# A change to a kernel

A Trainium2 kernel in raw Bass. Each change is traced through the code before it is run; then its result is given, and at the end why.

## The inputs

From the reference program:

~~~python
D_MODEL = 1024
BATCH = 1
SEQ = 2048
DEPTH = 1
CTX_LEN = 256
GRID_W = 64
CONV_WIDTH = 512
HGRN_WIDTH = 512
MIX_WIDTH = CONV_WIDTH + HGRN_WIDTH
HGRN_HEAD_DIM = 128
HGRN_HEADS = HGRN_WIDTH // HGRN_HEAD_DIM
CONV_K = 31
CONV_PAD = (CONV_K - 1) // 2
CHUNK = 64
N_EXPERTS = 16
EXPERT_FF = D_MODEL
CAPACITY_FACTOR = 2
N_MOD = 6
EPS = 1e-6
OFF_CONV_A = 0
OFF_CONV_B = OFF_CONV_A + CONV_WIDTH
OFF_Q = OFF_CONV_B + CONV_WIDTH
OFF_I = OFF_Q + HGRN_WIDTH
OFF_FF = OFF_I + HGRN_WIDTH
OFF_FB = OFF_FF + HGRN_WIDTH
OFF_G = OFF_FB + HGRN_WIDTH
IN_COLS = OFF_G + HGRN_WIDTH
kernel_name = 'hymba_conformer_hgrn2_ecmoe_dit'
_drawn_inputs = setup_inputs
def setup_inputs(seed: int = 0) -> dict:
    key = jax.random.key(seed)
    ks = jax.random.split(key, 21)
    f32 = jnp.float32
    def nrm(k, shape, scale):
        return jax.random.normal(k, shape, f32) * scale
    return {
        'x': nrm(ks[0], (BATCH, SEQ, D_MODEL), 1.0),
        'c': nrm(ks[1], (BATCH, D_MODEL), 1.0),
        'ctx': nrm(ks[2], (BATCH, CTX_LEN, D_MODEL), 1.0),
        'c_ctx': nrm(ks[3], (D_MODEL,), 1.0),
        'ada_w': nrm(ks[4], (DEPTH, D_MODEL, N_MOD * D_MODEL), D_MODEL ** -0.5),
        'ada_b': nrm(ks[5], (DEPTH, N_MOD * D_MODEL), 0.02),
        'norm1_g': 1.0 + nrm(ks[6], (DEPTH, D_MODEL), 0.02),
        'w_in': nrm(ks[7], (DEPTH, D_MODEL, IN_COLS), D_MODEL ** -0.5),
        'conv_taps': nrm(ks[8], (DEPTH, CONV_K, CONV_WIDTH), CONV_K ** -0.5),
        'conv_bias': nrm(ks[9], (DEPTH, CONV_WIDTH), 0.02),
        'conv_ln_g': 1.0 + nrm(ks[10], (DEPTH, CONV_WIDTH), 0.02),
        'conv_ln_b': nrm(ks[11], (DEPTH, CONV_WIDTH), 0.02),
        'hgrn_lb_logits': nrm(ks[12], (DEPTH + 1, 2, HGRN_WIDTH), 0.5),
        'hgrn_norm_g': 1.0 + nrm(ks[13], (DEPTH, HGRN_WIDTH), 0.02),
        'w_out': nrm(ks[14], (DEPTH, MIX_WIDTH, D_MODEL), MIX_WIDTH ** -0.5),
        'norm2_g': 1.0 + nrm(ks[15], (DEPTH, D_MODEL), 0.02),
        'router_w': nrm(ks[16], (DEPTH, D_MODEL, N_EXPERTS), D_MODEL ** -0.5),
        'w_gate': nrm(ks[17], (DEPTH, N_EXPERTS, D_MODEL, EXPERT_FF), D_MODEL ** -0.5),
        'w_up': nrm(ks[18], (DEPTH, N_EXPERTS, D_MODEL, EXPERT_FF), D_MODEL ** -0.5),
        'w_down': nrm(ks[19], (DEPTH, N_EXPERTS, EXPERT_FF, D_MODEL), EXPERT_FF ** -0.5),
        'final_g': 1.0 + nrm(ks[20], (D_MODEL,), 0.02),
    }
def setup_inputs(seed=0):
    import zlib
    import numpy as np
    out = dict(_drawn_inputs(seed))
    spreads = {}
    factors = {'ctx': 6.908,
     'c_ctx': 5.569,
     'norm1_g': 2.703,
     'conv_bias': 16.882,
     'conv_ln_g': 34.736,
     'conv_ln_b': 38.463,
     'hgrn_norm_g': 13.742,
     'final_g': 8.747,
     'norm2_g': 8.0}
    for name, (base, spread) in spreads.items():
        noise = np.random.default_rng([zlib.crc32(name.encode()), seed]).standard_normal(out[name].shape)
        drawn = base * np.exp(spread * noise) if base else spread * noise
        out[name] = __import__('jax').numpy.asarray(drawn.astype(out[name].dtype))
    for name, factor in factors.items():
        out[name] = (out[name] * factor).astype(out[name].dtype)
    return out
~~~

## The kernel

This version passes the check below. Parts that the changes do not touch are left out, as marked.

~~~python
from contextlib import ExitStack
import concourse.bass as bass
from concourse import mybir
F32 = mybir.dt.float32
BF16 = mybir.dt.bfloat16
I32 = mybir.dt.int32
U32 = mybir.dt.uint32
ACT = mybir.ActivationFunctionType
ALU = mybir.AluOpType
AX = mybir.AxisListType
P = 128
D = 1024
KD = D // P
# ... lines 14 to 16 left out
SEG = 512
# ... lines 18 to 25 left out
CH = 32
# ... lines 27 to 32 left out
class Mem:
    def __init__(self, nc, ctx, side=None):
        self.nc, self.ctx, self.side = nc, ctx, side
    def sb(self, name, shape, dt=F32):
        return self.ctx.enter_context(self.nc.sbuf_tensor(name, shape, dt, side=self.side))
    def ps(self, name, shape, dt=F32):
        return self.ctx.enter_context(self.nc.psum_tensor(name, shape, dt))
    def sem(self, name):
        return self.nc.alloc_semaphore(name)
# ... lines 42 to 57 left out
def modulate_stage(nc, K, I, scr, CW_):
    NCH = 4
    LATER = (4, 5)
    groups = [(0, 2)] + [(2 + 4 * s, 4) for s in range(NSEG)]
    NQ = len(groups) * KD
    with nc.cleanup_on_exit(), ExitStack() as ctx:
# ... lines 64 to 66 left out
        cmix = m.sb("cmix", [P, KD, CH])
        gsel = m.sb("gsel", [P, 2])
        big = m.sb("big", [P, NCH, KD, SEG])
        xc = CW_.first[:].rearrange("p a s k n -> p (a s k n)").bitcast(F32).rearrange("p (n d) -> p n d", d=D)
        xg1 = m.sb("xg1", [P, 4, D])
        modrow = m.sb("modrow", [P, 2 * D])
        adab = modrow[0:1].rearrange("p (n e) -> p n e", e=SEG)
        modc = m.sb("modc", [P, 2 * KD, 2])
        n1c = m.sb("n1c", [P, KD])
        A1 = m.sb("A1", [P, KD, 2])
        junk = m.sb("junk", [P, D], BF16)
        ss = m.sb("ss", [P, 5, 4])
        rstd = m.sb("rstd", [P, 5, 4])
        hf = m.sb("hf", [P, 4, SEG])
        pm = K["pab"]
        pt = [K["pout"][i // 2][:, i % 2] for i in range(4)]
        csil = m.sb("csil", [P, 2, KD])
        adab2 = m.sb("adab2", [1, 2, SEG])
        c_in, col_in, adab_in, ada_in, x_in = (m.sem("c_in"), m.sem("col_in"), m.sem("adab_in"), m.sems("ada_in", NCH + 2),
# ... lines 86 to 91 stand in the diff
        ada_v = I["ada_w"][0].rearrange("(p k) e -> p k e", k=KD)
        def rows_of(g):
            if g < 2:
                return (xc, xg1[:])[g]
            return big[:, g - 2].rearrange("p k e -> p (k e)").rearrange("p (n d) -> p n d", d=D)
        def later(n):
            if n == 4:
                return big[:, 3]
            return xg1[:].rearrange("p n d -> p (n d)").rearrange("p (k e) -> p k e", e=SEG)
        def on_dve(q):
            return q % 2 == 1
        def wait_lo(engine, q):
# ... lines 104 to 107 left out
        def lo(engine, q):
            g, k = divmod(q, KD)
            t0, n = groups[g]
# ... lines 111 to 113 left out
        with nc.Block() as block:
            @block.sync
            def _(sp):
                def load_rows(g):
                    t0, n = groups[g]
                    src = I["ctx"][0] if g == 0 else I["x"][0, (t0 - 2) * P:(t0 - 2 + n) * P, :]
                    if g >= 2:
                        sp.wait_ge(mod_ps, g - 1)
# ... lines 122 to 126 left out
                for g in range(2, len(groups)):
                    load_rows(g)
                    if g < 4:
                        CW_.load(sp, g - 2)
                for n in LATER:
                    if n == 4:
                        sp.wait_ge(mod_ps, NCH)
                    else:
                        sp.wait_ge(tp_ps, 2 * KD)
                    sp.dma_start(later(n), ada_v[:, :, n * SEG:(n + 1) * SEG]).then_inc(ada_in[n], 16)
                for s in range(2, 4):
# ... lines 138 to 144 stand in the diff
                with nc.allow_non_contiguous_dma(reason="1024 single norm weights into columns"):
                    pool.dma_start(n1c[:], I["norm1_g"][0].rearrange("(k p) -> p k", p=P)).then_inc(col_in, 16)
                for q in range(NQ):
                    if not on_dve(q):
                        pool.wait_ge(hi_ok, q + 1)
                        lo(nc.gpsimd, q)
                    if q in (KD + 4, KD + 6):
                        w = (q - KD - 4) // 2
                        pool.wait_ge(CW_.hi_ok, w + 1)
                        CW_.low(nc.gpsimd, w, CW_.first[:, 0, w], CW_.first[:, 1, w])
            @block.scalar
            def _(act):
# ... lines 157 to 159 left out
                act.dma_start(adab2[:], I["ada_b"][:, 4 * SEG:6 * SEG].rearrange("a (n e) -> a n e", e=SEG)).then_inc(adab_in, 16)
                act.wait_ge(c_in, 32)
                nc.scalar.activation(cth[:], cc[:], ACT.Tanh, scale=0.5).then_inc(c_th, 1)
                def square(g, j):
                    t0, n = groups[g]
# ... lines 165 to 170 left out
                    if j == n - 1:
                        act.wait_ge(ss_ok, t0 + n)
                        act.wait_ge(K["const_ok"], K["n_const"])
                        nc.scalar.activation(ss[:, g, 0:n], ss[:, g, 0:n], ACT.Sqrt, bias=K["eps"][:, 0:1],
                                             scale=1.0 / D).then_inc(std_ok, 1)
                for g in range(2):
                    for j in range(groups[g][1]):
                        square(g, j)
                act.wait_ge(a1_ok, 1)
                for g, (t0, n) in enumerate(groups):
                    s = 0 if g else 1
                    for k in range(KD):
                        q = g * KD + k
                        act.wait_ge(tp_ps, q + 1)
                        if q >= 4:
                            wait_lo(act, q - 4)
                        nc.scalar.activation(hf[:, q % 4, 0:n * P], pt[q % 4][:, 0:n * P], ACT.Identity,
                                             bias=modc[:, k, s:s + 1], scale=A1[:, k, s:s + 1]).then_inc(hf_ok, 1)
                        if g == 0 and k >= KD - 4:
                            square(2, k - (KD - 4))
                        if k >= KD - 4 and 1 <= g < len(groups) - 2:
                            square(g + 2, k - (KD - 4))
                        if g == 1 and k in (2, 4):
# ... lines 194 to 199 stand in the diff
                nc.vector.scalar_tensor_tensor(csil[:], cth[:], 1.0, cc[:], ALU.add, ALU.mult).then_inc(c_sil, 1)
                dve.wait_ge(c_sil, 1)
                nc.vector.tensor_scalar(K["sil"][:], csil[:, 0, :], 0.5, None, ALU.mult).then_inc(c_mix, 1)
                for s in range(2):
                    nc.vector.tensor_scalar(cmix[:, :, 16 * s:16 * s + 16],
                                            csil[:, s, :].unsqueeze(2).broadcast_to([P, KD, 16]), 0.5, None,
                                            ALU.mult).then_inc(c_mix, 1)
                dve.wait_ge(K["const_ok"], K["n_const"])
                nc.vector.tensor_reduce(gsel[:], K["ident"][:].rearrange("p (g s e) -> p s e g", g=4, s=2)[:, :, 0, :], AX.X, ALU.add)\
                    .then_inc(c_mix, 1)
                def mod_out(n):
                    dve.wait_ge(mod_ps, n + 1)
                    nc.vector.tensor_copy(modrow[:, n * SEG:(n + 1) * SEG], pm[n][:]).then_inc(mod_sb, 1)
                def inverse(g):
                    n = groups[g][1]
# ... lines 215 to 217 left out
                def normed(g, j):
                    row = rows_of(g)[:, j, :]
                    nc.vector.tensor_scalar(row, row, rstd[:, g, j:j + 1], None, ALU.mult).then_inc(xn_ok, 1)
# ... lines 221 to 224 left out
                for g in range(2):
                    inverse(g)
                    for j in range(groups[g][1]):
# ... lines 228 to 238 left out
                dve.wait_ge(a1_ok, 1)
                for g, (t0, n) in enumerate(groups):
                    s = 0 if g else 1
                    for k in range(KD):
                        q = g * KD + k
                        dve.wait_ge(hf_ok, q + 1)
                        nc.vector.tensor_copy(K["hhi"][:, k, t0 * P:(t0 + n) * P], hf[:, q % 4, 0:n * P]).then_inc(hi_ok, 1)
                        if on_dve(q):
                            dve.wait_ge(hi_ok, q + 1)
                            lo(nc.vector, q)
                        if k < 4 and 1 <= g < len(groups) - 1:
# ... lines 250 to 260 stand in the diff
                pe.wait_ge(c_mix, 4)
                pe.wait_ge(adab_in, 32)
                for n in range(NCH):
                    nc.tensor.matmul(pm[n][0:CH], K["ones"][0:1, 0:CH], adab[0:1, n, :], start=True, stop=False,
                                     skip_group_check=True)
                def column_groups(n):
                    pe.wait_ge(ada_in[n], 16)
                    for k in range(KD):
                        j = k % 4
                        last = nc.tensor.matmul(pm[n][j * CH:(j + 1) * CH], cmix[:, k, :], big[:, n, k, :],
                                                start=(0 < k < 4), stop=(k >= 4), skip_group_check=True)
                    last.then_inc(mod_ps, 1)
                def columns(q):
                    pe.wait_ge(mod_sb, q + 1)
                    for a in range(4):
                        j = 4 * q + a
# ... lines 277 to 282 stand in the diff
                    if r == 0:
                        pe.wait_ge(CW_.lo_ok, 2)
                        pe.wait_ge(hi_ok, (n + 2) * KD)
                        pe.wait_ge(lod_ok, (n + 2) * KD // 2)
                        pe.wait_ge(lop_ok, (n + 2) * KD // 2)
                        pe.wait_ge(mod_sb, ab + 1 if n == 0 else 5 + ab)
                    t0 = TC + n * SEG
                    w = CW_.first[:, part // 2, ab, k, :]
                    x = K["hlo" if part == 1 else "hhi"][:, k, t0:t0 + SEG]
                    ins = nc.tensor.matmul(K["pab"][2 * n + ab][:], w, x, start=(r == 0), stop=(r == 3 * KD - 1))
                    if mm == 6 * KD - 1:
                        ins.then_inc(CW_.ab_ps, 1)
# ... lines 295 to 300 left out
                for g, (t0, n) in enumerate(groups):
                    tiles += n
                    pe.wait_ge(xn_ok, tiles)
                    for k in range(KD):
                        q = g * KD + k
                        if q >= 4:
                            pe.wait_ge(hf_ok, q - 3)
                        else:
                            pe.wait_ge(modc_sb, q + 1)
                        for j in range(n):
                            last = nc.tensor.transpose(pt[q % 4][:, j * P:(j + 1) * P],
                                                       rows_of(g)[:, j, k * P:(k + 1) * P], K["ident"][:])
                        last.then_inc(tp_ps, 1)
# ... lines 314 to 333 stand in the diff
    SLAB += [(COL_I + h * P, 4 + h) for h in range(HEADS)]
    SLAB += [(COL_A + 2 * P, 0), (COL_B + 2 * P, 1), (COL_A + 3 * P, 2), (COL_B + 3 * P, 3)]
    SLAB += [(COL_Q + h * P, h) for h in range(HEADS)] + [(COL_G + h * P, 4 + h) for h in range(HEADS)]
# ... lines 337 to 344 stand in the diff
    def low(self, engine, s, hi, out):
        engine.tensor_tensor(out, self.st[:, s % 4], hi, ALU.subtract).then_inc(self.lo_ok, 1)
    def load(self, sp, s):
        col = self.SLAB[s][0]
        sp.dma_start(self.st[:, s % 4], self.src[:, :, col:col + P]).then_inc(self.loaded[s % 4], 16)
class GateWeights:
    def __init__(self, m, I, st):
        self.src = I["w_in"][0].rearrange("(k p) n -> p k n", p=P)
        self.st = st[:, 0:2]
        self.hi = st[:, 2].rearrange("p k n -> p (k n)").bitcast(BF16).rearrange("p (d k n) -> p d k n", d=2, k=KD)
        self.lo = st[:, 3].rearrange("p k n -> p (k n)").bitcast(BF16).rearrange("p (d k n) -> p d k n", d=2, k=KD)
        self.loaded, self.hi_ok, self.lo_ok = m.sems("hw_in", 2), m.sem("hw_hi"), m.sem("hw_lo")
# ... lines 357 to 365 left out
def conv_stage(nc, K, I, scr, CW_, GW_):
    SLAB = CW_.SLAB
# ... lines 368 to 375 left out
        if n >= 1:
            KIND.insert(first + 1, ("mod", n - 1))
        LN_JOBS.append(range(first, first + WITH_LN + (n >= 1)))
    KIND.insert(-1, ("mod", NSEG - 1))
    REST = range(LN_JOBS[-1][-1] + 1, len(KIND))
    JOBS = len(KIND)
    MOD_JOB = [j for j in range(JOBS) if KIND[j][0] == "mod"]
    NB = 3
    EH = SEG // 2
    with nc.cleanup_on_exit(), ExitStack() as ctx:
        m = Mem(nc, ctx)
        wst = CW_.st
# ... lines 388 to 394 stand in the diff
        cb = m.sb("cb", [P, NCT])
        lg = m.sb("lg", [P, 2, NCT])
        sq = m.sb("sq", [P, NCT, SEG])
        rs = m.sb("rs", [P, SEG])
        y = m.sb("y", [P, 2, SEG])
        tl = m.sb("tl", [P, 2, SEG])
        mh = m.sb("mh", [P, 2, SEG], BF16)
        ml = m.sb("ml", [P, 2, SEG], BF16)
        ada = u[:].rearrange("p a t -> p (a t)").rearrange("p (s k e) -> p s k e", s=2, k=KD)
        msum = m.sb("msum", [P, SEG])
        adab = m.sb("adab", [NSEG, SEG])
        pa, pb = K["pab"][0::2], K["pab"][1::2]
        pmu, pva = pa, pb
        pjob = [K["pout"][i // 2][:, i % 2] for i in range(4)]
        job_ps, job_ok, job_out = m.sem("job_ps"), m.sem("job_ok"), m.sems("job_out", NB)
        gt_ok, gj_ok = m.sem("cgt_ok"), m.sem("cgj_ok")
        late_out = m.sems("late_out", NB)
# ... lines 412 to 418 stand in the diff
        y_ok, yh_ok, t_ok, o_ok, mh_ok, ml_ok = (m.sem("y_ok"), m.sem("yh_ok"), m.sem("t_ok"), m.sem("o_ok"),
                                                 m.sem("mh_ok"), m.sem("ml_ok"))
        m_out = m.sems("m_out", 2)
        ada_v = I["ada_w"][0].rearrange("(p k) e -> p k e", k=KD)
        LATE = range(JOBS - 3, JOBS)
        def high(w):
            return CW_.first[:, 0, w] if w < 2 else whi[:, w - 2]
        def low(w):
            return CW_.first[:, 1, w] if w < 2 else wlo[:, w - 2]
        def gates(j):
            return sum(KIND[i][0] == "g" for i in range(j + 1))
# ... lines 430 to 434 left out
        def to_store(j):
            what, r = KIND[j]
            if what == "v":
                return scr["v"][:, :, r, :].rearrange("h p d -> p h d"), jb[:, j % NB].rearrange("p (h d) -> p h d", h=HEADS)
            if what == "mod":
                return scr["modrows"][2 + r:3 + r, :], jb[0:1, j % NB]
            return scr[what][r // NSEG, :, r % NSEG * SEG:(r % NSEG + 1) * SEG], jb[:, j % NB]
        with nc.Block() as block:
            @block.sync
            def _(sp):
                for s in range(4, len(SLAB)):
                    sp.wait_ge(w_lo, s - 3)
                    CW_.load(sp, s)
# ... lines 448 to 450 left out
                sp.wait_ge(tap_ok, NCT * TAPS)
# ... lines 452 to 456 left out
                for n in range(NSEG):
                    for c in range(NCT):
# ... lines 459 to 464 left out
                        for part, buf in ((0, mh), (1, ml)):
                            dst = scr["mixed"][4 * n:4 * n + 4, :, part, c, :]
# ... lines 467 to 497 left out
            def _(act):
                def w_split(s):
                    act.wait_ge(w_in[s % 4], 16 * (s // 4 + 1))
                    if 8 <= s < 12:
                        act.wait_ge(ab_ps, NSEG * ((s - 8) // 2 + 1))
                    elif 12 <= s < 16:
                        act.wait_ge(ab_ps, NSEG * NCT)
                    elif s >= 16:
                        act.wait_ge(job_ps, JV)
                    CW_.high(nc, s, high(SLAB[s][1]))
                def job(j):
                    act.wait_ge(job_ps, j + 1)
                    if j >= NB:
                        act.wait_ge(job_out[j % NB], 16 * (j // NB))
                    if KIND[j][0] == "g":
                        nc.scalar.activation(jb[:, j % NB], pjob[j % 4], ACT.Tanh, scale=0.5).then_inc(gt_ok, 1)
                        return
                    rows = slice(0, 1) if KIND[j][0] == "mod" else slice(0, P)
                    nc.scalar.activation(jb[rows, j % NB], pjob[j % 4][rows], ACT.Copy).then_inc(job_ok, 1)
                for c in range(NCT):
                    for n in range(NSEG):
                        q = c * NSEG + n
# ... lines 520 to 526 stand in the diff
                        else:
                            job(q - NSEG)
                    if c < 2:
                        w_split(8 + 2 * c)
                        w_split(9 + 2 * c)
                for j in range(WITH_U, WITH_U + WITH_TAPS):
                    job(j)
                    for s in {WITH_U: (12, 13, 14, 15), JV: (16, 17, 18, 19)}.get(j, ()):
                        w_split(s)
                def squares(n):
                    for c in range(NCT):
                        act.wait_ge(xc_ok, n * NCT + c + 1)
# ... lines 539 to 541 left out
                nc.scalar.activation(GW_.lbd[:], GW_.lbd[:], ACT.Tanh, scale=0.5).then_inc(GW_.lb_ok, 1)
                squares(0)
                for n in range(NSEG):
# ... lines 545 to 550 left out
                    nc.scalar.activation(rs[:], rs[:], ACT.Exp, scale=-0.5).then_inc(rs_ok, 1)
# ... lines 552 to 564 left out
                    for c in range(NCT):
# ... lines 566 to 570 left out
                        nc.scalar.activation(y[:, q % 2], sl, ACT.Identity, bias=lg[:, 1, c:c + 1],
                                             scale=lg[:, 0, c:c + 1]).then_inc(yh_ok, 1)
                        act.wait_ge(yh_ok, q + 1)
                        nc.scalar.activation(tl[:, q % 2], y[:, q % 2], ACT.Tanh).then_inc(t_ok, 1)
# ... lines 575 to 584 left out
            def _(dve):
                def w_split(s):
                    dve.wait_ge(w_hi, s + 1)
                    w = SLAB[s][1]
                    CW_.low(nc.vector, s, high(w), low(w))
                def gated(c, n):
                    q = c * NSEG + n
                    dve.wait_ge(b_th, q + 1)
                    nc.vector.scalar_tensor_tensor(u[:, c % 2, n * SEG:(n + 1) * SEG], th[:, q % 2], 1.0, pa[q % 2][:],
                                                   ALU.add, ALU.mult).then_inc(u_ok, 1)
# ... lines 595 to 607 left out
                for c in range(NCT):
                    dve.wait_ge(u_ok, NSEG * (c + 1))
                    dve.wait_ge(par_ok, 2)
                    acc, up = co[:, c, :], u[:, c % 2, :]
                    nc.vector.tensor_scalar(acc, up, taps[:, c, PAD:PAD + 1], cb[:, c:c + 1], ALU.mult, ALU.add)\
                        .then_inc(tap_ok, 1)
                    steps += 1
                    a3, u3 = acc.rearrange("p (r w) -> p r w", w=GW), up.rearrange("p (r w) -> p r w", w=GW)
                    for k in range(TAPS):
# ... lines 617 to 625 left out
                        dve.wait_ge(tap_ok, steps)
                        nc.vector.scalar_tensor_tensor(o, i, taps[:, c, k:k + 1], o, ALU.mult, ALU.add).then_inc(tap_ok, 1)
# ... lines 628 to 638 left out
                dve.wait_ge(tap_ok, steps)
                def channel_sum(n):
# ... lines 641 to 643 left out
                    nc.vector.tensor_tensor(th[:], x[:, 0:2], x[:, 2:4], ALU.add).then_inc(sx_ok, 1)
                    dve.wait_ge(sx_ok, 2 * n + 1)
                    nc.vector.tensor_tensor(th[:, 0], th[:, 0], th[:, 1], ALU.add).then_inc(sx_ok, 1)
# ... lines 647 to 656 left out
                def modulation(e):
# ... lines 658 to 662 left out
                    nc.vector.tensor_scalar(out, ada[:, h, 0, :], K["sil"][:, 0:1], None, ALU.mult).then_inc(ada_ok, 1)
                    for k in range(1, KD):
                        dve.wait_ge(ada_ok, e * KD + k)
                        nc.vector.scalar_tensor_tensor(out, ada[:, h, k, :], K["sil"][:, k:k + 1], out, ALU.mult, ALU.add)\
# ... lines 667 to 722 left out
            def _(pe):
                def job(j):
# ... lines 725 to 733 left out
                    elif what == "mod":
                        pe.wait_ge(adab_in, 16)
                        pe.wait_ge(ada_ok, 2 * KD * (r + 1))
                        nc.tensor.matmul(bank[0:1, :], K["ones"][:, 0:1], msum[:], start=True, stop=False)
# ... lines 738 to 746 left out
                for c in range(NCT):
                    pe.wait_ge(w_lo, (2, 4, 10, 12)[c])
                    for n in range(2 if c == 0 else 0, NSEG):
                        q = c * NSEG + n
                        if q >= 2:
                            pe.wait_ge(u_ok, q - 1)
                        t0 = TC + n * SEG
                        for s, bank in ((2 * c % 4, pa), (2 * c % 4 + 1, pb)):
# ... lines 755 to 757 left out
                        last.then_inc(ab_ps, 1)
# ... lines 759 to 762 left out
                def mean(n):
# ... lines 764 to 766 left out
                    nc.tensor.matmul(pmu[n % 2][:], K["mean_cw"][:], th[:, 0], start=True, stop=True).then_inc(mu_ps, 1)
# ... lines 768 to 785 left out
def heads_stage(nc, K, I, scr, GW_):
# ... lines 787 to 789 left out
    BLK = P // CH
# ... lines 791 to 835 left out
    with nc.cleanup_on_exit(), ExitStack() as ctx:
# ... lines 837 to 869 left out
        pm = m.ps("hpm", [P, SEG])
# ... lines 871 to 891 left out
        lpm = [pm[:], pj[1], po[0][:], po[1][:]]
# ... lines 893 to 898 left out
        def diagonal(p, n, j0=0, count=BLK):
            base = KX[:, p, j0 * (P + CH):j0 * (P + CH) + 1]
            return bass.AP(base.tensor, base.offset, [list(base.ap[0]), [BLK * P, n], [P + CH, count], [1, CH]])
        def towards(p, n, i, j0, count):
            return KX[:, p].rearrange("p (t i s) -> p t i s", i=BLK, s=P)[:, 0:n, i, j0 * CH:(j0 + count) * CH]\
                .rearrange("p t (b j) -> p t b j", j=CH)
# ... lines 905 to 917 left out
        with nc.Block() as block:
            @block.sync
            def _(sp):
# ... lines 921 to 924 left out
                def load(h):
                    wait(sp, u_ps, U(h, 2 - NU))
                    hv = scr["v"][bass.ds(h, 1)].rearrange("h p t d -> p (h t) d")
                    hq = scr["q"][bass.ds(h, 1)].rearrange("h p t -> p (h t)")
# ... lines 929 to 940 left out
                def store(r, js):
                    for j in js:
                        wait(sp, hml_ok, r * NSEG + j + 1)
                        for part, buf in ((1, ml), (0, mh)):
                            n = READ[j]
                            dst = scr["mixed"][4 * n:4 * n + 4, :, part, bass.ds(r + NCT, 1), :]
# ... lines 947 to 949 left out
                def one(h, prev, cur, nxt):
# ... lines 951 to 954 left out
                    if cur:
                        wait(sp, hm_ok, h * NSEG)
                        sp.dma_start(gT[:], scr["g"][bass.ds(h, 1)].rearrange("h p t -> p (h t)")).then_inc(g_in, 16)
# ... lines 958 to 967 left out
                for t in range(2):
                    sp.dma_start(K["out_mx"][t][:, :, 0:KD - 1], scr["mixed"][t, :, :, 0:KD - 1, :]).then_inc(mx_in, 16)
                wait(sp, mx_in, 32)
            @block.gpsimd
            def _(pool):
# ... lines 973 to 982 left out
                def decay_k(h, i):
                    h, i = at(h, i)
                    p, n, nt = i % 2, size(i), tiles(i)
                    b4 = lambda t: t[:, p, 0:n].rearrange("p (t b j) -> p t b j", b=BLK, j=CH)
# ... lines 987 to 992 left out
                    nc.gpsimd.tensor_tensor(b4(KK), diagonal(p, nt), se[:, p, 0:nt, 4:8].unsqueeze(3)
                                            .broadcast_to([P, nt, BLK, CH]), ALU.mult).then_inc(kd_ok, 1)
                    if UNITS[i][1] >= 0:
                        for to, j0, count, c in cross(p):
                            nc.gpsimd.tensor_tensor(towards(p, nt, to, j0, count), diagonal(p, nt, j0, count),
                                                    se[:, p, 0:nt, c:c + count].unsqueeze(3)
                                                    .broadcast_to([P, nt, count, CH]), ALU.mult).then_inc(kx_ok, 1)
# ... lines 1000 to 1019 left out
            def _(act):
# ... lines 1021 to 1024 left out
                def gate(h, i):
# ... lines 1026 to 1031 left out
                    nc.scalar.activation(g, pj[p][:, 0:n], ACT.Relu, bias=capz[:, 0:1], scale=-1.0).then_inc(th_ok, 1)
                    wait(act, th_ok, U(h, i) + 1)
                    nc.scalar.activation(g, g, ACT.Exp, bias=capz[:, 0:1], scale=-1.0).then_inc(ez_ok, 1)
                    wait(act, ez_ok, U(h, i) + 1)
                    nc.scalar.activation(g, g, ACT.Ln, bias=1.0).then_inc(sp_ok, 1)
                def logs(h, i):
# ... lines 1038 to 1042 left out
                    nc.scalar.activation(KK[:, p, 0:n], KK[:, p, 0:n], ACT.Exp, bias=lh[:, d, 0:1], scale=-1.0).then_inc(kk_ok, 1)
# ... lines 1044 to 1046 left out
                    nc.scalar.activation(E[:, p, 0:n], KK[:, p, 0:n], ACT.Ln, bias=1.0, scale=-1.0).then_inc(lf_ok, 1)
                def exps(h, i):
# ... lines 1049 to 1055 left out
                    nc.scalar.activation(B[:, p, 0:n], B[:, p, 0:n], ACT.Exp, scale=-1.0).then_inc(eb_ok, 1)
# ... lines 1057 to 1074 left out
                def mean_log(r, j):
# ... lines 1076 to 1078 left out
                    nc.scalar.activation(rsb[:, j % 2], pm[:], ACT.Ln, bias=K["eps"][:, 0:1]).then_inc(ln_ok, 1)
                def inverse_root(r, j):
                    wait(act, ln_ok, r * NSEG + j + 1)
                    nc.scalar.activation(rsb[:, j % 2], rsb[:, j % 2], ACT.Exp, scale=-0.5).then_inc(rs_ok, 1)
# ... lines 1083 to 1133 left out
                def last_inverse_root(j):
                    wait(act, ln_ok, LAST * NSEG + j + 1)
                    nc.scalar.activation(lrs[j], lrs[j], ACT.Exp, scale=-0.5).then_inc(rs_ok, 1)
# ... lines 1137 to 1148 left out
            def _(dve):
# ... lines 1150 to 1157 left out
                def sums(h, i):
                    h, i = at(h, i)
                    p, n, nt, d = i % 2, size(i), tiles(i), UNITS[i][0]
                    mid, end = (CH // 2 - 1, P - 1) if d == 0 else (CH // 2, 0)
# ... lines 1162 to 1166 left out
                    b4 = B[:, p, 0:n].rearrange("p (t b j) -> p t b j", b=BLK, j=CH)
# ... lines 1168 to 1174 left out
                    nc.vector.tensor_tensor(b4, b4, s3[:, :, 0:4].unsqueeze(3).broadcast_to([P, nt, BLK, CH]),
# ... lines 1176 to 1193 left out
                def decay_q_start(h, i):
# ... lines 1195 to 1201 left out
                    b4 = lambda t: t[:, p].rearrange("p (t b j) -> p t b j", b=BLK, j=CH)
                    nc.vector.tensor_tensor(b4(QI), b4(E), se[:, p, :, 0:4].unsqueeze(3).broadcast_to([P, ST, BLK, CH]),
# ... lines 1204 to 1338 left out
            def _(pe):
                def project(h, i, mm):
                    h, i = at(h, i)
                    d, n, t0 = UNITS[i][0], size(i), tok0(i)
                    k = mm // 3
                    if mm == 0:
                        wait(pe, w_lo, h * 2 + d + 1)
                        wait(pe, th_ok, U(h, i - 1))
                    w = (whi, whi, wlo)[mm % 3][:, d, k, :]
                    x = K[("hhi", "hlo", "hhi")[mm % 3]][:, k, t0:t0 + n]
                    ins = nc.tensor.matmul(pj[i % 2][:, 0:n], w, x, start=(mm == 0), stop=(mm == 3 * KD - 1))
                    if mm == 3 * KD - 1:
# ... lines 1351 to 1359 left out
                def score(h, i, n):
# ... lines 1361 to 1368 left out
                    keys = max((n % BLK + 1) * CH, KEYS_MIN) if p == 0 else P
                    ins = nc.tensor.matmul(pat[0:keys, n * CH:(n + 1) * CH], KX[:, p, n * P:n * P + keys],
                                           E[:, p, n * CH:(n + 1) * CH], start=True, stop=True)
# ... lines 1372 to 1388 left out
                def output(h, i, mm):
# ... lines 1390 to 1394 left out
                    if mm == (0 if second else ST):
# ... lines 1396 to 1400 left out
                    if mm < ST:
                        if second:
                            nc.tensor.matmul(po[p][:, mm * P:(mm + 1) * P], v[:, v0 + mm, :],
                                             AT[:, seg_of(i), mm * P:(mm + 1) * P], start=(mm == 0), stop=False,
                                             skip_group_check=True)
                    else:
                        n = mm - ST
                        t = order(i)[n]
                        _, b, k = start(i, n)
                        ins = nc.tensor.matmul(po[p][:, t * P:(t + 1) * P], S[:, d, b, k, :], QI[:, p, t * P:(t + 1) * P],
                                               start=(n == 0 and not second), stop=(n == ST - 1), skip_group_check=True)
                        if n == ST - 1:
                            ins.then_inc(o_ps, 1)
                def mean(r, j):
                    wait(pe, osq_ok, r * NSEG + j + 1)
                    wait(pe, ln_ok, r * NSEG + j)
                    nc.tensor.matmul(pm[:], K["mean_p"][:], sqb[:, j % 2], start=True, stop=True).then_inc(ms_ps, 1)
                for i in range(1, 3):
                    for mm in range(3 * KD):
                        project(0, i, mm)
                transposes(0, 0)
                def one(h, prev, cur, nxt):
                    for i in range(NU):
                        ahead = there(i + 3, prev, cur, nxt)
                        for mm in range(ST):
                            if cur:
                                update(h, i, mm)
                            if ahead:
                                project(h, i + 3, mm)
                        for mm in range(2 * ST):
                            if there(i - 1, prev, cur, nxt):
                                output(h, i - 1, mm)
                            if ahead and mm < ST:
                                project(h, i + 3, ST + mm)
                            if mm == ST - 1:
                                for r, j in due(h, i, 9, prev, cur):
                                    mean(r, j)
                        near = there(i + 1, prev, cur, nxt)
                        if near:
                            transposes(h, i + 1)
                        for n in range(ST * BLK):
                            if ahead:
                                project(h, i + 3, 2 * ST + n)
                            if near:
# ... lines 1445 to 1453 left out
                for mm in range(2 * ST):
                    output(LAST, NU - 1, mm)
# ... lines 1456 to 1474 left out
class Selection:
# ... lines 1476 to 1479 left out
    def __init__(self, m):
# ... lines 1481 to 1486 left out
        self.before = m.sb("before", [P, P], BF16)
# ... lines 1488 to 1491 left out
        self.x1_out, self.row_out = m.sems("x1_out", 2), m.sems("orow_out", 2)
# ... lines 1493 to 1497 left out
    def second_gate(self, nc, pe, K, part):
        for i in part:
            n, k = divmod(i, KD)
            row = K["pout"][0][0:1, n, :]
# ... lines 1502 to 1504 left out
            nc.tensor.matmul(row, K["sil"][:, k:k + 1], self.gada[:, n, k, :], start=(k == 0), stop=False)
            if k == KD - 1:
                nc.tensor.matmul(row, K["ones"][0:1, 0:1], self.gadab[0:1, n, :], start=False, stop=True).then_inc(self.g_ps, 1)
# ... lines 1508 to 1520 left out
def outproj_stage(nc, K, I, scr, SEL):
    with nc.cleanup_on_exit(), ExitStack() as ctx:
        m = Mem(nc, ctx)
        whi, wlo = K["out_hi"], K["out_lo"]
        rw = m.sb("rw", [P, KD, CH])
# ... lines 1526 to 1536 left out
        row32 = m.sb("row", [P, 2, ROWW], I32)
        row = row32[:].bitcast(BF16)
# ... lines 1539 to 1559 left out
        x1_out, row_out = SEL.x1_out, SEL.row_out
# ... lines 1561 to 1571 left out
        with nc.Block() as block:
            @block.sync
            def _(sp):
                def load_mixed(t, p, n):
                    wait(sp, out_ps[p], n)
                    sp.dma_start(mx[p][:, :, 0:KD - 1], scr["mixed"][bass.ds(t, 1), :, :, 0:KD - 1, :]
# ... lines 1578 to 1581 left out
                def store_x1(t, p, n):
                    wait(sp, x1_ok[p], n + 1)
                    sp.dma_start(tile_rows(scr["y"], t), x1[:, p]).then_inc(x1_out[p], 16)
                def store_row(t, p, n):
                    wait(sp, pr_ok[p], n + 1)
                    wait(sp, lo_ok[p], n + 1)
                    sp.dma_start(tile_rows(scr["rows"], t), row32[:, p]).then_inc(row_out[p], 16)
# ... lines 1589 to 1608 left out
            def _(pool):
                nc.gpsimd.memset(rw[:, :, NE:CH], 0.0).then_inc(rz_ok, 1)
                SEL.constants(nc, pool, K)
            @block.scalar
            def _(act):
                nc.scalar.activation(whi[:, 6:8], K["out_st"][:, 6:8], ACT.Copy).then_inc(w_hi, 1)
                for j, r in enumerate((0, 2, 1)):
                    act.dma_start(mrow[:, j], scr["modrows"][2 * r:2 * r + 2, :].rearrange("a n -> (a n)")
# ... lines 1617 to 1619 left out
                def front(t, p, n):
# ... lines 1621 to 1623 left out
                    nc.scalar.activation(st[:, p, 1:2], st[:, p, 0:1], ACT.Sqrt, bias=K["eps"][:, 0:1], scale=1.0 / D)\
                        .then_inc(sd_ok[p], 1)
                def cast(p, n):
                    wait(act, h2_ok[p], n + 1)
                    wait(act, row_out[p], n * 16)
                    nc.scalar.activation(row[:, p, 0:D], h2[:, p], ACT.Copy).then_inc(hi_ok[p], 1)
# ... lines 1630 to 1664 left out
            def _(dve):
# ... lines 1666 to 1670 left out
                nc.vector.tensor_reduce(pick[:], K["ident"][:].rearrange("p (g e) -> p e g", e=CH)[:, 0:NE, :], AX.X, ALU.add)\
# ... lines 1672 to 1697 left out
                def low(p, n):
                    wait(dve, hi_ok[p], n + 1)
                    nc.vector.tensor_tensor(row[:, p, D:2 * D], h2[:, p], row[:, p, 0:D], ALU.subtract).then_inc(lo_ok[p], 1)
# ... lines 1701 to 1733 left out
            def _(pe):
# ... lines 1735 to 1758 left out
                def logits(p, n):
# ... lines 1760 to 1764 left out
                    for k in range(KD):
                        g = k % 4 * CH
                        last = nc.tensor.matmul(plgT[p][g:g + CH], rw[:, k, :], h2T[:, k * P:(k + 1) * P], start=(k < 4),
                                                stop=(k >= 4), skip_group_check=True)
                    last.then_inc(lt_ps[p], 1)
                def gathered(p, n):
# ... lines 1771 to 1774 left out
                    nc.tensor.matmul(plg[p], lgT[:, p], pick[:], start=True, stop=True, skip_group_check=True)\
# ... lines 1776 to 1838 left out
def topk_stage(nc, K, I, scr, EW, SEL):
    NCK, W, STEPS = SEL.NCK, SEL.W, SEL.STEPS
    with nc.cleanup_on_exit(), ExitStack() as ctx:
        m = Mem(nc, ctx)
        pr, onesw, same, before = SEL.pr, SEL.onesw, SEL.same, SEL.before
        near = Mem(nc, ctx, "right")
        tmp = near.sb("tmp", [P, 3, W])
        gt = near.sb("gt", [P, W])
        eq = near.sb("eq", [P, W])
        cg = near.sb("cg", [P, W])
        ce = near.sb("ce", [P, W])
        slot = near.sb("slot", [P, W])
        cand = near.sb("cand", [P, 2, 3])
        cnt3 = near.sb("cnt3", [P, 2, 3], BF16)
        acc = near.sb("accp", [P, 2, 4])
        cnt = near.sb("cnt", [P, 2], BF16)
        base = near.sb("base", [P, 4])
        sT = near.sb("sT", [P, NE, NCK, 2])
# ... lines 1857 to 1862 left out
        grow = near.sb("grow", [1, 2, SEG])
        g_ps, g_sb, g_out = SEL.g_ps, m.sem("g_sb"), m.sem("g_out")
        fin, ofs, slo, trp, ve = m.sem("tfin"), m.sem("tofs"), m.sem("tslo"), m.sem("ttrp"), m.sem("tve")
        with nc.Block() as block:
# ... lines 1867 to 1876 left out
            def _(sp):
                for i in range(2):
                    sp.wait_ge(SEL.x1_out[i], 16 * NT // 2)
                    sp.wait_ge(SEL.row_out[i], 16 * NT // 2)
# ... lines 1881 to 1883 left out
                sp.dma_start(scr["modrows"][6:8, :].rearrange("(a n) e -> a n e", a=1), grow[:]).then_inc(g_out, 16)
# ... lines 1885 to 1964 left out
def moe_stage(nc, K, I, scr, EW, out):
    NB, NS, HALVES, HEAD_START = EW.NB, EW.NS, EW.HALVES, EW.HEAD_START
    wst, whi, wlo, w_in, w_hi, w_lo = EW.st, EW.hi, EW.lo, EW.loaded, EW.hi_ok, EW.lo_ok
    with nc.cleanup_on_exit(), ExitStack() as ctx:
# ... lines 1969 to 2018 left out
        def experts(engine, prep, body, last=None):
# ... lines 2020 to 2022 left out
        with nc.Block() as block:
            @block.sync
            def _(sp):
# ... lines 2026 to 2045 left out
                def row_group(g):
                    for t in range(4 * g, 4 * g + 4):
                        sp.dma_start(row_tile(t), scr["y"][t * P:(t + 1) * P, :]).then_inc(yt_in[g], 16)
# ... lines 2049 to 2058 left out
            def _(pool):
                pool.dma_start(g2[:], scr["modrows"][6:8, :].rearrange("a n -> (a n)").partition_broadcast(P))\
# ... lines 2061 to 2064 left out
                def prep(e, first=False):
# ... lines 2066 to 2072 left out
                    for s in range(2):
                        pool.indirect_dma_start(out=rows32[:, s, :], out_offset=None, in_=scr["rows"],
                                                in_offset=bass.IndirectOffsetOnAxis(ap=idn[:, s:s + 1], axis=0))\
                            .then_inc(got, 16)
                def body(e, nxt):
# ... lines 2078 to 2080 left out
                    for s in range(2):
# ... lines 2082 to 2084 left out
                        pool.indirect_dma_start(out=scr["y"], out_offset=bass.IndirectOffsetOnAxis(ap=idc[:, s:s + 1], axis=0),
                                                in_=ysb[:, s, :], in_offset=None, compute_op=ALU.add).then_inc(put, 16)
                def last(e, nxt):
                    wait(pool, put, e * 32)
                    for s in range(2):
                        pool.indirect_dma_start(out=ygat[:, s, :], out_offset=None, in_=scr["y"],
# ... lines 2091 to 2107 left out
            def _(act):
# ... lines 2109 to 2122 left out
                def hidden(e, j, nxt):
# ... lines 2124 to 2128 left out
                    nc.scalar.activation(thb[:, j % 2], pgu[j % 2][:, 0, :], ACT.Tanh, scale=0.5).then_inc(mth_ok, 1)
# ... lines 2130 to 2134 left out
                def row_squares(n):
# ... lines 2136 to 2141 left out
                    nc.scalar.activation(junk[:, 0:D], row_tile(t), ACT.Square, scale=D ** -0.5,
# ... lines 2143 to 2147 left out
                def gathered_squares(q):
# ... lines 2149 to 2152 left out
                    nc.scalar.activation(junk[:, D:D + SEG], ygat[:, s, c * SEG:(c + 1) * SEG], ACT.Square, scale=D ** -0.5,
# ... lines 2154 to 2373 left out
def build(nc, I, out, debug=False):
    kind = "ExternalOutput" if debug else "Internal"
    scr = {
        "modrows": nc.dram_tensor("s_modrows", [8, SEG], F32, kind=kind).ap(),
        "q": nc.dram_tensor("s_q", [HEADS, P, T], F32, kind=kind).ap(),
        "g": nc.dram_tensor("s_g", [HEADS, P, T], F32, kind=kind).ap(),
        "v": nc.dram_tensor("s_v", [HEADS, P, TC // P + NT, P], F32, kind=kind).ap(),
        "mixed": nc.dram_tensor("s_mixed", [NT, P, 2, KD, P], BF16, kind=kind).ap(),
        "rows": nc.dram_tensor("s_rows", [T, ROWW], I32, kind=kind).ap(),
        "y": nc.dram_tensor("s_y", [T, D], F32, kind=kind).ap(),
    }
    with ExitStack() as whole:
        m = Mem(nc, whole)
        selecting = ExitStack()
        K = {"ident": m.sb("ident", [P, P]), "identb": m.sb("identb", [P, P], BF16), "ones": m.sb("ones", [P, P]),
             "sil": m.sb("sil", [P, KD]), "mean_cw": m.sb("mean_cw", [P, P]), "mean_p": m.sb("mean_p", [P, P]), "eps": m.sb("eps", [P, 1]),
             "const_ok": m.sem("const_ok"), "n_const": 8,
             "iot": m.sb("iot", [P, P]), "pcol": m.sb("pcol", [P, 1]), "tcol": m.sb("tcol", [P, P // NE, 2])}
        with nc.Block() as block:
            @block.gpsimd
            def _(pool):
                for t, val in (("ident", 0.0), ("identb", 0.0), ("ones", 1.0), ("mean_cw", 1.0 / CW),
# ... lines 2396 to 2401 left out
        with ExitStack() as mixer:
            mm = Mem(nc, mixer)
            K["hhi"] = mm.sb("hhi", [P, KD, TC + T], BF16)
            K["hlo"] = mm.sb("hlo", [P, KD, TC + T], BF16)
            early = ExitStack()
            CW_ = ConvWeights(mm, I, Mem(nc, early, "right"))
            GW_ = GateWeights(mm, I, CW_.st)
            K["pout"] = [Mem(nc, selecting).ps(f"pout{i}", [P, 2, SEG]) for i in range(2)]
            K["pab"] = [Mem(nc, early).ps(f"pab{i}", [P, SEG]) for i in range(4)]
            modulate_stage(nc, K, I, scr, CW_)
            conv_stage(nc, K, I, scr, CW_, GW_)
# ... lines 2413 to 2420 left out
            heads_stage(nc, K, I, scr, GW_)
            SEL = Selection(Mem(nc, selecting, "right"))
            outproj_stage(nc, K, I, scr, SEL)
# ... lines 2424 to 2426 left out
        with nc.cleanup_on_exit(), ExitStack() as experts:
            EW = ExpertWeights(Mem(nc, experts), I)
            topk_stage(nc, K, I, scr, EW, SEL)
            selecting.close()
            moe_stage(nc, K, I, scr, EW, out)
# ... lines 2432 to 2449 left out
~~~

## The check

Each version is built for the chip and then run in the instruction-level simulator with its race detector on. The run must end, and the outputs must be finite and agree with the reference within bounds. A version can fail by a data race, a semaphore race, a deadlock, NaN or inf, wrong values, a read of memory that it has not written, or a refusal by the build. The simulator fills memory that was never written with NaN and refuses most reads of bytes that still belong to an earlier tile.

## Change 1, to the kernel above

~~~diff
--- before.py
+++ after.py
@@ -86,6 +86,7 @@
                                                m.sems("x_in", len(groups)))
         c_th, c_sil, c_mix, row_out = m.sem("c_th"), m.sem("c_sil"), m.sem("c_mix"), m.sem("row_out")
         mod_ps, mod_sb, modc_ps, modc_sb = m.sem("mod_ps"), m.sem("mod_sb"), m.sem("modc_ps"), m.sem("modc_sb")
+        part_sb, part_ps = m.sem("part_sb"), m.sem("part_ps")
         a1_ok, ss_ok, std_ok, rstd_ok, xn_ok = m.sem("a1_ok"), m.sem("ss_ok"), m.sem("std_ok"), m.sem("rstd_ok"), m.sem("xn_ok")
         tp_ps, hf_ok, hi_ok, lod_ok, lop_ok = (m.sem("tp_ps"), m.sem("hf_ok"), m.sem("hi_ok"), m.sem("lod_ok"),
                                                m.sem("lop_ok"))
@@ -138,7 +139,7 @@
                     CW_.load(sp, s)
                 for n in LATER:
                     sp.wait_ge(mod_sb, n + 1)
-                    sp.dma_start(scr["modrows"][n - 4:n - 3, :], modrow[0:1, (n - 4) * SEG:(n - 3) * SEG]).then_inc(row_out, 16)
+                    sp.dma_start(scr["modrows"][n - 4:n - 3, :], modrow[0:1, (n - 2) * SEG:(n - 1) * SEG]).then_inc(row_out, 16)
                 sp.wait_ge(row_out, 32)
             @block.gpsimd
             def _(pool):
@@ -194,6 +195,8 @@
                             w = (k - 2) // 2
                             act.wait_ge(CW_.loaded[w], 16)
                             CW_.high(nc, w, CW_.first[:, 0, w])
+                act.wait_ge(CW_.ab_ps, 1)
+                nc.scalar.activation(CW_.th[:, 0], K["pab"][1][:], ACT.Tanh, scale=0.5).then_inc(CW_.b_th, 1)
             @block.vector
             def _(dve):
                 dve.wait_ge(c_th, 1)
@@ -250,11 +253,16 @@
                             if k == 0:
                                 inverse(g + 1)
                             normed(g + 1, k)
-                        if (g, k) in ((3, 7), (4, 6)):
+                        if (g, k) in ((3, 6), (4, 6)):
                             c = LATER[g - 3]
                             dve.wait_ge(mod_ps, c + 1)
                             dve.wait_ge(modc_ps, 4)
-                            nc.vector.tensor_copy(modrow[0:1, (c - 4) * SEG:(c - 3) * SEG], pm[2 + c % 2][0:1, :]).then_inc(mod_sb, 1)
+                            nc.vector.tensor_copy(modrow[:, (c - 4) * SEG:(c - 3) * SEG], pm[2 + c % 2][:]).then_inc(part_sb, 1)
+                        if (g, k) in ((4, 1), (4, 7)):
+                            c = LATER[k // 4]
+                            dve.wait_ge(part_ps, c - 3)
+                            nc.vector.tensor_tensor(modrow[0:1, (c - 2) * SEG:(c - 1) * SEG], pm[2 + c % 2][0:1, :],
+                                                    adab2[0:1, c - 4, :], ALU.add).then_inc(mod_sb, 1)
             @block.tensor
             def _(pe):
                 pe.wait_ge(K["const_ok"], K["n_const"])
@@ -277,6 +285,10 @@
                         last = nc.tensor.matmul(pt[q][:, 2 * a:2 * a + 2], modrow[:, j * P:(j + 1) * P], gsel[:], start=True,
                                                 stop=True, skip_group_check=True)
                     last.then_inc(modc_ps, 1)
+                def combine(c):
+                    pe.wait_ge(part_sb, c - 3)
+                    nc.tensor.matmul(pm[2 + c % 2][0:1, :], gsel[:, 0:1], modrow[:, (c - 4) * SEG:(c - 3) * SEG],
+                                     start=True, stop=True).then_inc(part_ps, 1)
                 def first_product(n, mm):
                     ab, r = divmod(mm, 3 * KD)
                     k, part = divmod(r, 3)
@@ -314,20 +326,23 @@
                         i = (g - 2) * KD + k - 5
                         if 0 <= i < 2 * KD:
                             c, kk = LATER[i // KD], i % KD
-                            row = pm[2 + c % 2][0:1, :]
+                            j = kk % 4
                             if kk == 0:
                                 pe.wait_ge(ada_in[c], 16)
                                 pe.wait_ge(mod_sb, c % 2 + 3)
-                            nc.tensor.matmul(row, K["sil"][:, kk:kk + 1], later(c)[:, kk, :], start=(kk == 0), stop=False)
+                            last = nc.tensor.matmul(pm[2 + c % 2][j * CH:(j + 1) * CH], cmix[:, kk, :], later(c)[:, kk, :],
+                                                    start=(kk < 4), stop=(kk >= 4), skip_group_check=True)
                             if kk == KD - 1:
-                                nc.tensor.matmul(row, K["ones"][0:1, 0:1], adab2[0:1, c - 4, :], start=False,
-                                                 stop=True).then_inc(mod_ps, 1)
+                                last.then_inc(mod_ps, 1)
                             for mm in range(3 * i, 3 * i + 3):
                                 first_product(0, mm)
-                        if g == len(groups) - 1:
-                            for mm in range(3 * k, 3 * k + 3):
+                        if (g, k) == (4, 0):
+                            combine(4)
+                        if g == 4 and k >= 4:
+                            for mm in range(5 * (k - 4), 5 * (k - 4) + 5):
                                 first_product(1, mm)
-                for mm in range(3 * KD, 6 * KD):
+                combine(5)
+                for mm in range(20, 6 * KD):
                     first_product(1, mm)
 class ConvWeights:
     SLAB = [(COL_A, 0), (COL_B, 1), (COL_A + P, 2), (COL_B + P, 3)]
@@ -337,8 +352,9 @@
     def __init__(self, m, I, near):
         self.st = m.sb("wst", [P, 4, KD, P])
         self.loaded, self.hi_ok, self.lo_ok = m.sems("cw_in", 4), m.sem("cw_hi"), m.sem("cw_lo")
-        self.ab_ps = m.sem("ab_ps")
+        self.ab_ps, self.b_th = m.sem("ab_ps"), m.sem("b_th")
         self.first = near.sb("wfirst", [P, 2, 2, KD, P], BF16)
+        self.th = near.sb("th", [P, 2, SEG])
         self.src = I["w_in"][0].rearrange("(k p) n -> p k n", p=P)
     def high(self, nc, s, out):
         nc.scalar.activation(out, self.st[:, s % 4], ACT.Copy).then_inc(self.hi_ok, 1)
@@ -388,7 +404,7 @@
         whi = m.sb("whi", [P, 6, KD, P], BF16)
         wlo = m.sb("wlo", [P, 6, KD, P], BF16)
         jb = m.sb("jb", [P, NB, SEG])
-        th = m.sb("th", [P, 2, SEG])
+        th = CW_.th
         u = m.sb("u", [P, 2, T])
         co = m.sb("co", [P, NCT, T])
         taps = m.sb("taps", [P, NCT, TAPS])
@@ -412,7 +428,7 @@
         par_in, par_ok = m.sem("par_in"), m.sem("par_ok")
         w_in, w_hi, w_lo = CW_.loaded, CW_.hi_ok, CW_.lo_ok
         ada_in, adab_in, ada_ok = m.sems("cada_in", 2), m.sem("cadab_in"), m.sem("cada_ok")
-        ab_ps, b_th, u_ok, tap_ok = CW_.ab_ps, m.sem("b_th"), m.sem("u_ok"), m.sem("tap_ok")
+        ab_ps, b_th, u_ok, tap_ok = CW_.ab_ps, CW_.b_th, m.sem("u_ok"), m.sem("tap_ok")
         sx_ok, ss_ok = m.sem("sx_ok"), m.sem("css_ok")
         mu_ps, xc_ok, sq_ok, va_ps, ln_ok, rs_ok = (m.sem("mu_ps"), m.sem("xc_ok"), m.sem("sq_ok"), m.sem("va_ps"),
                                                     m.sem("cln_ok"), m.sem("rs_ok"))
@@ -520,7 +536,8 @@
                         act.wait_ge(ab_ps, q + 1)
                         if q >= 2:
                             act.wait_ge(u_ok, q - 1)
-                        nc.scalar.activation(th[:, q % 2], pb[q % 2][:], ACT.Tanh, scale=0.5).then_inc(b_th, 1)
+                        if q:
+                            nc.scalar.activation(th[:, q % 2], pb[q % 2][:], ACT.Tanh, scale=0.5).then_inc(b_th, 1)
                         if c == 0:
                             for s in ((), (2, 3, 4, 5), (6,), (7,))[n]:
                                 w_split(s)
~~~

### Trace

1. Hunks in order.
 - Semaphores `part_sb`, `part_ps` are added.
 - SP stores `modrow[0:1, (n - 2) * SEG:(n - 1) * SEG]` for n = 4, 5.
 - ACT ends the stage with a Tanh of `K["pab"][1]` into `CW_.th[:, 0]`, raising `b_th`.
 - DVE copies all of `pm[2 + c % 2]` into `modrow` at (3,6) and (4,6), and adds `adab2` at (4,1) and (4,7).
 - PE gains `combine(c)`.
 - The LATER products use `cmix` on four 32-partition groups. `first_product(1, ...)` runs 5 per k from (4,4), and the rest from 20.
 - `ConvWeights` owns `b_th` and `th`, which conv aliases; conv skips the Tanh for q = 0.

2. Do the LATER products give the right sums? `cmix[:, kk, :]` is [128, 32], with columns 0..15 holding `csil[:, 0, kk] * 0.5`, the same value as `K["sil"]`. kk = 0..3 writes partitions 0, 32, 64, 96 with `start=(kk < 4)`, and kk = 4..7 adds onto the same groups. By the Trainium skill's PSUM page, a `first_mm` clears one bank over the quadrants its output touches, so the four starts do not disturb each other. All 128 partitions of the bank are written before the DVE copy, so no stale row enters.

3. Does `gsel[:, 0:1]` pick one row per group? `ident` viewed as `(g s e)` with g=4, s=2 and e=0, summed over g, puts ones at partitions 0, 32, 64, 96 for s=0. `combine` therefore sums rows j*32, the four partial sums for c. It is the fourth `c_mix` increment, and PE has `pe.wait_ge(c_mix, 4)`. The product is [128,1] by [128,512], fp32, into one bank: legal. The bias comes once, in the DVE add; the old bias matmul is gone. The sum is complete.

4. PE order with five groups. i = (g-2)*8 + k - 5.
 - c = 4 covers i = 0..7, from (2,5) to (3,4), in `pm[2]`; `mod_ps` becomes 5.
 - c = 5 covers i = 8..15, from (3,5) to (4,4), in `pm[3]`; `mod_ps` becomes 6.
 - The waits `mod_sb >= c % 2 + 3` are 3 and 4, after `mod_out(2)` and `mod_out(3)` read those banks.
 - `first_product(0, ...)` writes `pab[0]` and `pab[1]` only, apart from both.

5. Can the handshake deadlock?
 - DVE (3,6) needs `hf_ok >= 31`, whose transposes PE issues at (3,6), and `mod_ps >= 5` from (3,4). It raises `part_sb` to 1.
 - PE (4,0) needs group 4's rows, normed at DVE g = 3, k < 4, so before (3,6). Then `combine(4)` waits `part_sb >= 1`, and `part_ps` becomes 1.
 - DVE (4,1) needs `hf_ok >= 34`, fed by PE (4,1), whose transpose q = 33 waits only `hf_ok >= 30`. Then `part_ps >= 1` holds and `mod_sb` becomes 5.
 - PE (4,4) first finishes c = 5, then `first_product(1, 0)` waits `mod_sb >= 5`, which DVE (4,1) gives without needing PE beyond (4,1).
 - DVE (4,6) needs `hf_ok >= 39` from PE (4,6), and `mod_ps >= 6` from (4,4); `part_sb` becomes 2.
 - `combine(5)` stands after the loop. DVE (4,7) needs `hf_ok >= 40`, whose transposes precede it, then `part_ps >= 2`; `mod_sb` becomes 6.
 - mm = 24 waits `mod_sb >= 5 + 1` and comes after `combine(5)` in PE's order.
 No cycle appears. Of the other waits of mm = 0, `hi_ok >= 24` and `lod_ok` and `lop_ok >= 12` concern groups 0 to 2, and `CW_.lo_ok >= 2` was already passed by `first_product(0, 0)`.

6. Are the mm counts complete? k = 4..7 gives 0..4, 5..9, 10..14, 15..19; then `range(20, 48)`. Each mm is issued once, and mm = 47 raises `ab_ps`.

7. Bank hazards.
 - `combine(4)` rewrites `pm[2][0:1]` only after `part_sb >= 1`, which is the completed copy.
 - Meanwhile PE fills `pm[3]` and `pab[1]`, other banks.
 - DVE's read of `pm[2]` at (4,1) is released by `part_ps`, and PE next writes `pab[2]` after `mod_sb >= 5`.
 - For `pm[3]` the copy follows `mod_ps >= 6`, `combine(5)` follows `part_sb >= 2`, and `first_product(1, 24)` follows `mod_sb >= 6`.
 - While `combine(5)` writes `pm[3]`, the open group is in `pab[2]`, so its start clears nothing that is still needed.

8. `modrow` has 2*D = 2048 columns, four SEG.
 - Copies land in columns 0:512 and 512:1024; results in 1024:1536 and 1536:2048 of row 0.
 - `columns(q)` read all four; DVE waits `modc_ps >= 4` before the first copy, and all later writes are behind it on DVE.
 - SP's slices for n = 4, 5 equal DVE's for c = 4, 5, after `mod_sb >= 5` and 6; `LATER[1 // 4]` is 4 and `LATER[7 // 4]` is 5.

9. The DVE add has one PSUM input, one SBUF input on partition 0 and an SBUF output: within the one-PSUM-input rule of the skill. Is `adab2` loaded before DVE reads it? DVE has no direct wait on `adab_in`, but PE's `pe.wait_ge(adab_in, 32)` precedes `combine`, whose `part_ps` releases DVE. Ordered.

10. The moved Tanh. `ab_ps >= 1` is reached when PE finishes `first_product(0, 47)` at (4,4); PE needs nothing from ACT after its last `hf_ok`, so ACT can stand there. Conv's q = 0 would use `pb[0]`, and `K["pab"][1::2][0]` is `pab[1]`, with the same scale and the same `th[:, 0]`. PE is then writing `pab[2]` and `pab[3]`: no shared bank. `b_th` reaches 1, conv's q = 1 raises it to 2, and `gated` waits q + 1: counts agree. PE's q = 2 in conv waits `u_ok >= 1`, which follows `gated(0, 0)`.

11. Do `th` and `b_th` survive the stage? They are made beside `first` and `ab_ps`, outside both stages' `cleanup_on_exit`; `th` lies on `early`, like `first`, which conv reads. The close of `early` is in left-out lines.

12. Space, since 4096 bytes enter modulate.
 - Shared: constants 2920, `hhi` and `hlo` 73728, `wst` 16384, `wfirst` 8192, total 101224, plus gate extras G, unseen.
 - Modulate: 65536 + 16384 + 8192 + 8192 + 4096 + 2048 + 1024 + 456 of small ones = 105928, plus `cc` and `cth`, about 128. With `th`: 211376 + G.
 - Conv without `th`: `whi`/`wlo` 24576, `jb` 6144, `u` 16384, `co` 32768, small 544, `sq` 8192, `rs` 2048, `y` and `tl` 8192, `mh` and `ml` 4096, `msum` and `adab` 4096 = 107040. With `th` and the shared part: 212360 + G, the same before and after.
 The nominal limit is about 208 KiB. Modulate's new total is 984 bytes below conv's, a footprint that already fitted, so it fits too unless padding is unusual.

13. Weighing. Values, order, banks and space all close. The riskiest new access is `combine` rewriting row 0 of a bank that DVE has just copied, closed by `pe.wait_ge(part_sb, c - 3)`, with the return path closed by `mod_sb >= 5 + ab`. What remains is the narrow space margin and the unseen close of `early`. The forecast is a pass.

Verdict before the run: it passes the check (chance of passing: 90 in 100).

### Result

The version passed the check. It also gave the right result on a Trainium2 chip.

## Why change 1 passed

A near version deadlocked:

~~~text
DeadlockException: Deadlock detected!
simulate(): machine quiescent with 53 timeline(s) still parked — deadlock:
  core 0 I-101: parked on SemWait { wait: SyncWait { sync_type: semaphore, id: 135, ant_name: Some("mod_sb"), wait_mode: sem_ge_imm, wait_value: Some(5), wait_reg: None }, receive_overhead_ns: 0 }
  core 0 I-147: parked on SemWait { wait: SyncWait { sync_type: semaphore, id: 147, ant_name: Some("hi_ok"), wait_mode: sem_ge_imm, wait_value: Some(35), wait_reg: None }, receive_overhead_ns: 35 }
[cut]
~~~

From that version to this one:

~~~diff
--- before.py
+++ after.py
@@ -259,6 +259,6 @@
                             dve.wait_ge(modc_ps, 4)
                             nc.vector.tensor_copy(modrow[:, (c - 4) * SEG:(c - 3) * SEG], pm[2 + c % 2][:]).then_inc(part_sb, 1)
-                        if (g, k) in ((4, 3), (5, 2)):
-                            c = LATER[g - 4]
+                        if (g, k) in ((4, 1), (4, 7)):
+                            c = LATER[k // 4]
                             dve.wait_ge(part_ps, c - 3)
                             nc.vector.tensor_tensor(modrow[0:1, (c - 2) * SEG:(c - 1) * SEG], pm[2 + c % 2][0:1, :],
@@ -286,4 +286,8 @@
                                                 stop=True, skip_group_check=True)
                     last.then_inc(modc_ps, 1)
+                def combine(c):
+                    pe.wait_ge(part_sb, c - 3)
+                    nc.tensor.matmul(pm[2 + c % 2][0:1, :], gsel[:, 0:1], modrow[:, (c - 4) * SEG:(c - 3) * SEG],
+                                     start=True, stop=True).then_inc(part_ps, 1)
                 def first_product(n, mm):
                     ab, r = divmod(mm, 3 * KD)
@@ -333,13 +337,11 @@
                             for mm in range(3 * i, 3 * i + 3):
                                 first_product(0, mm)
-                        if (g, k) in ((4, 1), (5, 0)):
-                            c = LATER[g - 4]
-                            pe.wait_ge(part_sb, c - 3)
-                            nc.tensor.matmul(pm[2 + c % 2][0:1, :], gsel[:, 0:1], modrow[:, (c - 4) * SEG:(c - 3) * SEG],
-                                             start=True, stop=True).then_inc(part_ps, 1)
-                        if g == len(groups) - 1:
-                            for mm in range(3 * k, 3 * k + 3):
+                        if (g, k) == (4, 0):
+                            combine(4)
+                        if g == 4 and k >= 4:
+                            for mm in range(5 * (k - 4), 5 * (k - 4) + 5):
                                 first_product(1, mm)
-                for mm in range(3 * KD, 6 * KD):
+                combine(5)
+                for mm in range(20, 6 * KD):
                     first_product(1, mm)
 class ConvWeights:
~~~

The place most easily broken is the round trip for the late modulation rows. PE must run `combine(c)` before DVE can raise `mod_sb`, and PE's own `first_product(1, ...)` waits on `mod_sb`. Here `combine(4)` is issued at `(g, k) == (4, 0)`, and `if g == 4 and k >= 4` holds `first_product(1, 0)`, with its `mod_sb >= 5`, back to (4,4). `combine(5)` stands before mm 24, which waits for 6.

The near version started that product with `if g == len(groups) - 1` at (4,0), one trip before its combine at (4,1). By the code PE stops there on `mod_sb` 5: its combine lies behind the wait, so `part_ps` stays 0 and no DVE add comes. I-101 is parked on that value; the message names no engine, and it may be PE's wait or SP's `sp.wait_ge(mod_sb, n + 1)` for n = 4, which the same missing add holds up. No transpose follows q = 32, so `hi_ok` stops at 33. That fits I-147 on `hi_ok` 35, the wait Pool makes for q = 34.

Its second pair, (5,0) and (5,2), never runs, because `groups` has five entries, 0 to 4. This version's (4,7) and `combine(5)` do run.

The deciding rule comes from the code: on one engine's queue, a wait must not stand before the instruction that its own increment needs.

The trace in hindsight. The forecast was right. Step 5 decided it: it placed `combine(4)` at (4,0), DVE's add at (4,1) and the first `mod_sb >= 5` wait at (4,4), then showed `combine(5)` ahead of the wait for 6. Steps 6 and 7 closed the counts and the banks. 

The totals 101224, 211376 and 212360 and the 984-byte difference recount correctly, but the space step left G open and guessed at `cc` and `cth`. Step 11 rested on the left-out close of `early`. The pass settles the doubts over space and over the life of `th`.

To carry over. When one engine's result returns through a second engine to a wait on the first, check that the producing instruction precedes that wait in the first engine's issue order, and that every hard-coded loop index such as `(5, 0)` is reached.
